# A change to a kernel

A Trainium2 kernel in raw Bass. Each change is traced through the code before it is run; then its result is given, and at the end why.

## The inputs

From the reference program:

~~~python
D_MODEL = 1024
BATCH = 1
SEQ = 512
DEPTH = 2
HEAD_DIM = 64
N_HEADS_A = D_MODEL // (2 * HEAD_DIM)
N_HEADS_B = D_MODEL // (2 * HEAD_DIM)
N_HEADS_C = D_MODEL // (2 * HEAD_DIM)
A_WIDTH = N_HEADS_A * HEAD_DIM
B_WIDTH = N_HEADS_B * HEAD_DIM
HYB_IN = 3 * A_WIDTH + 3 * B_WIDTH + N_HEADS_B
DIFF_QK = 2 * N_HEADS_C * HEAD_DIM
DIFF_V = N_HEADS_C * 2 * HEAD_DIM
D_FF = 2816
CONV_WIDTH = 3
ROPE_THETA = 10000.0
DILATED_PATTERNS = ((128, 1), (512, 4), (2048, 16))
BLOCK_Q = 128
NORM_EPS = 1e-6
SUBLN_EPS = 1e-5
N_EVEN = (DEPTH + 1) // 2
N_ODD = DEPTH // 2
D_MIX = D_MODEL
W_CONV = D_MIX // 4
W_GLA = D_MIX // 4
W_MLA = D_MIX // 4
W_CFM = D_MIX // 4
SC_WIDTH = 3
GLA_HEADS = 4
GLA_DV = W_GLA // GLA_HEADS
GLA_DK = GLA_DV // 2
GLA_LOWRANK = 16
GLA_TAU = 16.0
GLA_CHUNK = 64
MLA_HEADS = 4
MLA_V_DIM = W_MLA // MLA_HEADS
MLA_NOPE = 64
MLA_ROPE = 32
MLA_Q_RANK = 256
MLA_KV_RANK = 128
ROPE_BASE = 10000.0
Q_BLOCK = 128
CFM_WIDTH = 31
FFN_CONV_WIDTH = 3
def setup_inputs(seed=0):
    out = dict(first_inputs(seed))
    for name, value in second_inputs(seed + 1).items():
        if name != "x":
            out[name + "_2"] = value
    return out
def setup_inputs(seed=0):
    import zlib
    import numpy as np
    out = dict(_drawn_inputs(seed))
    spreads = {}
    factors = {'diff_subln': 3.844,
     'ffn_conv_b': 6.098,
     'b_gla_a_2': 8.0,
     'g_gla_head_2': 8.0,
     'g_mla_q_2': 8.0,
     'g_mla_kv_2': 7.305,
     'g_cfm_ln_2': 8.0,
     'b_cfm_ln_2': 8.0,
     'g_branch_2': 5.26}
    for name, (base, spread) in spreads.items():
        noise = np.random.default_rng([zlib.crc32(name.encode()), seed]).standard_normal(out[name].shape)
        drawn = base * np.exp(spread * noise) if base else spread * noise
        out[name] = __import__('jax').numpy.asarray(drawn.astype(out[name].dtype))
    for name, factor in factors.items():
        out[name] = (out[name] * factor).astype(out[name].dtype)
    return out
~~~

## The kernel

This version passes the check below. Parts that the changes do not touch are left out, as marked.

~~~python
import math
from contextlib import ExitStack
import concourse.bass as bass
from concourse import mybir
import numpy as np
F32 = mybir.dt.float32
F32R = mybir.dt.float32r
I32 = mybir.dt.int32
U8 = mybir.dt.uint8
ALU = mybir.AluOpType
ACT = mybir.ActivationFunctionType
P = 128
T = 512
# ... lines 14 to 19 left out
DH = 64
# ... lines 21 to 33 left out
MLA_NOPE, MLA_ROPE = 64, 32
# ... lines 35 to 38 left out
GROUPS = [("hyb_in", B1_IN, W8), ("out0a", KD, KH * P), ("out0b", KD, KH * P), *ffn_groups(0),
          ("diff_in", DIFF_IN, W8), ("out1a", KD, KH * P), ("out1b", KD, KH * P), *ffn_groups(1),
          ("mix_in0", MIX_IN, W8), ("out2a", KD, KH * P), ("out2b", KD, KH * P), *ffn_groups(2),
          ("mix_in1", MIX_IN, W8), ("out3a", KD, KH * P), ("out3b", KD, KH * P), *ffn_groups(3)]
FIRST = {name: sum(t for _, t, _ in GROUPS[:n]) for n, (name, _, _) in enumerate(GROUPS)}
WIDTH = [w for _, t, w in GROUPS for _ in range(t)]
TILES = len(WIDTH)
# ... lines 46 to 53 stand in the diff
    posts = ([("AUP", d) for d in range(2)] + [("VG", j) for j in range(2)] + [("SUMS", d) for d in range(2)]
             + [("UKV", m) for m in range(4)] + [("UQ", m) for m in range(3)] + [("ROT", n) for n in range(2)]
             + [("VM", j) for j in range(2)])
    for unit in range(16):
        for name, at in SUMS_BEFORE.items():
# ... lines 59 to 68 left out
class Index:
    def __init__(self, n, i=None):
        self.n, self.i, self.slot = n, i, n % 2
    def at(self, k):
        return self.n + k if self.i is None else self.n + k + 2 * self.i
    def turn(self, k=0, by=1):
        v = by * (self.n // 2 + k)
        return v if self.i is None else v + by * self.i
    def after(self, k):
        return Index(self.n + k, self.i)
# ... lines 79 to 84 left out
class Link:
    def __init__(self, eng, sem):
        self.eng, self.sem, self.n, self.i, self.per = eng, sem, 0, None, 0
# ... lines 88 to 93 left out
    def mark(self, ins):
        ins.then_inc(self.sem, 1)
        self.n += 1
# ... lines 97 to 105 left out
        self.at, self.n = {}, 0
    def add(self, name, columns):
        self.at[name] = self.n
        self.n += columns
VEC = Vectors()
for _name, _columns in (
# ... lines 112 to 118 left out
        ("cfm_dw", 2 * CFM_W), ("sc_conv", 6), ("gla_b", 2), ("g_head", 2), ("g_q", 2), ("g_kv", 1),
        ("cfm_g", 2), ("cfm_b", 2), ("branch", KD))],
    ("inv_freq", 1), ("quarter", 2),
# ... lines 122 to 129 stand in the diff
def allocate(nc, ctx):
    b = Buffers()
    def sb(name, shape, dtype=F32):
        return ctx.enter_context(nc.sbuf_tensor(name, shape, dtype))
# ... lines 134 to 136 left out
    b.small = sb("small", [P, 16])
    b.lamp = sb("lamp", [P, 4])
# ... lines 139 to 157 left out
    b.sq = sb("sq", [P, 2, T])
# ... lines 159 to 169 left out
    def at(region, name, shape, dtype=F32, offset=0):
        n = int(np.prod(shape[1:]))
        limit = size if region == arena_at else 2 * KD * T
        assert offset + n <= limit, (name, offset + n, limit)
        return nc.alloc_sbuf_tensor_at(name, shape, dtype, offset=region + 4 * offset), (offset + n + 7) // 8 * 8
    b.n_hi, n = at(low_at, "n_hi", [P, KD, T], F32R)
    b.n_lo, _ = at(low_at, "n_lo", [P, KD, T], F32R, n)
# ... lines 177 to 184 left out
    b.heads, _ = at(arena_at, "heads", [P, 16, T], F32R)
    b.qk, n = at(arena_at, "qk", [P, 16, T])
# ... lines 187 to 189 left out
    b.vst, n = at(arena_at, "vst", [P, 2, T], F32, n)
# ... lines 191 to 194 left out
    b.cpad, _ = at(arena_at, "cpad", [P, 2, T + 2 * CPAD], F32, n)
    b.gate_in, _ = at(arena_at, "gate_in", [P, 4, T], F32, mx)
    b.probs2, n = at(arena_at, "probs2", [P, 6, T], F32, mx)
    b.pt2, n = at(arena_at, "pt2", [P, 2, NB, T], F32, n)
    b.scale4, _ = at(arena_at, "scale4", [P, 4, T], F32, n)
    b.decayed, _ = at(arena_at, "decayed", [P, 2, 2, T], F32, M_SB * T)
    b.G, b.X, b.S, b.O = (ctx.enter_context(nc.psum_tensor(f"bank_{x}", [P, 2, T], F32)) for x in "GXSO")
    def sem(name):
        return ctx.enter_context(nc.semaphore(name))
# ... lines 204 to 207 left out
    b.rare_in = sem("rare_in")
# ... lines 209 to 214 left out
    b.gemm_done = sem("gemm_done")
    b.evacuated = sem("evacuated")
    b.dve_order = sem("dve_order")
    b.act_order = sem("act_order")
    b.acc_ready = sem("acc_ready")
    b.last_ready = sem("last_ready")
    b.sum_done = sem("sum_done")
# ... lines 222 to 244 left out
    b.conv_done = sem("conv_done")
    b.silu_done = sem("silu_done")
    b.prod_done = sem("prod_done")
# ... lines 248 to 253 stand in the diff
    b.exped = sem("exped")
    b.scaled = sem("scaled")
    b.pt_ready = sem("pt_ready")
# ... lines 257 to 260 left out
    b.lam = sem("lam")
# ... lines 262 to 264 left out
    b.angle = sem("angle")
# ... lines 266 to 297 left out
    b.x_free = [sem(f"x_free{k}") for k in range(2)]
# ... lines 299 to 307 left out
    return FIRST[name], next(t for n, t, _ in GROUPS if n == name)
def load_tile(sp, b, g, weights, m, width):
    wait(sp, b.lo_ready, g.at(-1))
    sp.dma_start(b.raw[:, g.slot, 0:width], weights[m]).then_inc(b.loaded[g.slot], 16)
X_LOADS = 4
EARLY_TILES = 8
GAINS = VEC.at["conv_w0"]
SQUARE = CONST.at["ident"]
def load_start(sp, b, weights, x, const, vec, lam, glmask, pos):
    def tile(m):
        load_tile(sp, b, Index(m), weights, m, W8)
    per = KD // X_LOADS
    sp.dma_start(b.vec[:, 0:GAINS], vec[:, 0:GAINS]).then_inc(b.gains_in, 16)
    for n in range(X_LOADS):
        rows = slice(n * per, (n + 1) * per)
        sp.dma_start(b.h[:, rows, :], x[rows].rearrange("k p t -> p k t")).then_inc(b.x_in[n], 16)
        if n == 0:
            tile(0)
    tile(1)
    sp.dma_start(b.const[:, SQUARE:], const[:, SQUARE:]).then_inc(b.square_in, 16)
    tile(2)
# ... lines 329 to 347 stand in the diff
    if (tiles - done) % 2:
        load_tile(sp, b, Index(g0 + tiles - 1), weights, tiles - 1, width)
def split_lo(pool, b, g, width):
    pool.wait_ge(b.hi_ready, g.at(1))
    wait(pool, b.gemm_done, g.at(-1))
    pool.tensor_tensor(b.wlo[:, g.slot, 0:width], b.raw[:, g.slot, 0:width], b.whi[:, g.slot, 0:width],
                       ALU.subtract).then_inc(b.lo_ready, 1)
def split_lo_dve(dve, b, g):
    width = WIDTH[g.n]
    dve.wait_ge(b.hi_ready, g.n + 1)
    dve.tensor_tensor(b.wlo[:, g.slot, 0:width], b.raw[:, g.slot, 0:width], b.whi[:, g.slot, 0:width],
                      ALU.subtract).then_inc(b.lo_ready, 1)
def split_lo_group(pool, b, name):
    g0, tiles = group_tiles(name)
# ... lines 362 to 365 left out
    width, done = WIDTH[g0], 0
    if g0 == 0:
        pool.wait_ge(b.lo_ready, 2)
        done = 2
    if name == "diff_in":
        tiles = DVE_SPLITS - g0
# ... lines 372 to 376 left out
def split_hi(act, b, g, width=None):
    if width is None:
        if g.n >= TILES:
            return
        width = WIDTH[g.n]
    act.wait_ge(b.loaded[g.slot], g.turn(1, 16) if g.i is None else 16 * (g.n // 2 + 1) + 16 * g.i)
    wait(act, b.gemm_done, g.at(-1))
    act.activation(b.whi[:, g.slot, 0:width], b.raw[:, g.slot, 0:width], ACT.Copy).then_inc(b.hi_ready, 1)
def take(act, b, g, dst, scale=1.0, lead=True, width=None):
    act.wait_ge(b.gemm_done, g.at(1))
    act.activation(dst, b.G[:, g.slot, :], ACT.Copy, scale=scale).then_inc(b.evacuated, 1)
    if lead:
        split_hi(act, b, g.after(2), width)
def take_scaled(dve, b, g, dst, scale=1.0):
    dve.wait_ge(b.gemm_done, g.at(1))
    dve.scalar_tensor_tensor(dst, b.G[:, g.slot, :], float(scale), b.rstd[:, :], ALU.mult, ALU.mult).then_inc(b.evacuated, 1)
def gemm(pe, b, g, hi, lo, pieces, ready=None, part=None, hi_at=0, lo_at=0):
    if part is None or part[0] == 0:
        pe.wait_ge(b.lo_ready, g.at(1))
        wait(pe, b.evacuated, g.at(-1))
# ... lines 397 to 408 left out
def first_gemms_n(pe, b, g0, nlo, q=None):
# ... lines 410 to 415 left out
def norm_sum(pe, b, q):
    pe.wait_ge(b.acc_ready, q + 1)
    if q == 0:
        pe.matmul(b.S[:, 0, :], b.k["ones"], b.acc[:, :], start=True, stop=True).then_inc(b.sum_done, 1)
    else:
        pe.matmul(b.S[:, 0, :], b.k["ones"], b.acc[:, :], start=True, stop=False)
        pe.wait_ge(b.last_ready, q)
        pe.matmul(b.S[:, 0, :], b.k["ones"], b.sq[:, 0, :], start=False, stop=True).then_inc(b.sum_done, 1)
def rms_scale_act(act, b, link, q):
    exp_and_ln(act)
    act.wait_ge(b.sum_done, q + 1)
    link(act.activation(b.rstd[:, :], b.S[:, 0, :], ACT.Ln, bias=b.eps1, scale=1.0 / D))
    act.activation(b.rstd[:, :], b.rstd[:, :], ACT.Exp, scale=-0.5).then_inc(b.rstd_ready, 1)
# ... lines 429 to 440 left out
        self.n, self.g0, self.gain, self.bias, self.nhi, self.split = n, FIRST[group], gain, bias, nhi, split
        self.narrow, self.plain = group.startswith("out"), n == 0
        self.names = NARROW_ADDS if self.narrow else WIDE_ADDS
        self.before = (n // 2 + n % 2) * len(WIDE_ADDS) + n // 2 * len(NARROW_ADDS)
# ... lines 445 to 455 left out
def norm_tile_pe(pe, b, x, m):
    def first(src, start=False):
# ... lines 458 to 460 left out
    if m == 2:
        pe.wait_ge(b.part_ready, x.n + 1)
        pe.matmul(b.S[:, 0, :], b.k["ones"], b.acc[:, :], start=True, stop=True).then_inc(b.part_summed, 1)
# ... lines 464 to 491 left out
    pe.matmul(b.O[:, 0, :], b.k["ones"], b.h[:, 7, :], start=False, stop=True).then_inc(b.first_moment, 1)
    pe.wait_ge(b.shift_squared, 8 * x.n + 8)
    pe.matmul(b.S[:, 1, :], b.k["ones"], square_at(b, x, 7), start=False, stop=True).then_inc(b.second_moment, 1)
# ... lines 495 to 498 left out
def norm_tile_act(act, b, x, m):
    split_hi(act, b, Index(x.g0 + m + 2))
    if x.plain:
        act.wait_ge(b.evacuated, x.g0 + m + 1)
# ... lines 503 to 506 left out
    if m == 2:
        act.wait_ge(b.part_summed, x.n + 1)
        act.activation(b.mean[:, :], b.S[:, 0, :], ACT.Copy, scale=1.0 / (2 * P)).then_inc(b.shift_ready, 1)
# ... lines 510 to 517 left out
def norm_end_act(act, b, x):
# ... lines 519 to 525 left out
    act.activation(b.rstd[:, :], b.rstd[:, :], ACT.Exp, scale=-0.5).then_inc(b.scale_ready, 1)
# ... lines 527 to 543 left out
    def add(dst, one, two, name, before=None, shifted=0, squared=0):
# ... lines 545 to 626 left out
    g0, tiles = group_tiles(name)
# ... lines 628 to 632 left out
def products_act(act, b, name, gain=None):
    g0, tiles = group_tiles(name)
    width = WIDTH[g0]
    if gain:
        for k in range(tiles):
            split_hi(act, b, Index(g0 + k + 2))
            if k:
                act.wait_ge(b.evacuated, g0 + k)
                gained_hi_act(act, b, gain, k - 1)
        act.wait_ge(b.evacuated, g0 + tiles)
# ... lines 643 to 649 left out
def products_dve(dve, b, name, alpha):
    g0, tiles = group_tiles(name)
    for i, g, g_next in pairs(dve, g0, tiles):
        for s, x in enumerate((g, g_next)):
            h = b.h[:, bass.ds(2 * i + s, 1), :].rearrange("p a t -> p (a t)")
            dve.wait_ge(b.gemm_done, x.at(1))
            dve.scalar_tensor_tensor(h, h, float(alpha), b.G[:, x.slot, :], ALU.mult, ALU.add).then_inc(b.evacuated, 1)
def squared_products_dve(dve, b, link, name, gain, nhi):
    g0, tiles = group_tiles(name)
    link(dve.memset(b.acc[:, :], 0.0))
    for k in range(tiles):
        if k == tiles - 1:
            dve.sem_inc(b.acc_ready, 1)
        h = b.h[:, k, :]
        residual_dve(dve, b, Index(g0 + k), k)
        dve.wait_ge(b.evacuated, g0 + k + 1)
# ... lines 666 to 674 left out
    g0, tiles = group_tiles(name)
# ... lines 676 to 679 left out
def ffn_up_act(act, b, name, c0):
    g0, tiles = group_tiles(name)
# ... lines 682 to 699 left out
    if not scaled:
        act.wait_ge(b.evacuated, g0)
# ... lines 702 to 705 left out
def ffn_up_dve(dve, b, link, name, c0, first, taps_at, bias, gate_w, up_w):
    g0, tiles = group_tiles(name)
# ... lines 708 to 717 left out
    with dve.Fori(0, passes) as i:
# ... lines 719 to 722 left out
        dve.wait_ge(b.evacuated, g.at(1))
# ... lines 724 to 726 left out
        dve.wait_ge(b.evacuated, g.at(2))
# ... lines 728 to 738 left out
    for half, tag in enumerate("ab"):
# ... lines 740 to 747 left out
    for half, tag in enumerate("ab"):
# ... lines 749 to 755 left out
def ffn_dve(dve, b, link, f, gain=None, nhi=0, norm=None):
# ... lines 757 to 760 left out
    for half, tag in enumerate("ab"):
# ... lines 762 to 766 left out
        elif norm:
# ... lines 768 to 772 left out
def transpose_pe(pe, b, g, p, src):
    pe.wait_ge(b.evacuated, g.at(1))
    wait(pe, b.x_free[p.slot], p.turn())
    for j in range(NB):
        mm = pe.transpose(b.X[:, p.slot, j * P:(j + 1) * P], src[:, j * P:(j + 1) * P], b.k["ident"])
    mm.then_inc(b.posted, 1)
def rotate_pe(pe, b, g, p, src, rot):
    pe.wait_ge(b.evacuated, g.at(1))
    wait(pe, b.x_free[p.slot], p.turn())
    pe.matmul(b.X[:, p.slot, :], rot, src, start=True, stop=True).then_inc(b.posted, 1)
def keep_v_dve(dve, b, p, v, f):
# ... lines 784 to 795 stand in the diff
    a = ATT_HYB
    gemm(pe, b, Index(a.g0), b.n_hi, b.n_lo, KD, lambda k: pe.wait_ge(b.nlo_ready, k + 1))
    gemm(pe, b, Index(a.g0 + 1), b.n_hi, b.n_lo, KD, None, range(KD // 2))
# ... lines 799 to 802 left out
def diff_in_pe(pe, b):
    first_gemms_n(pe, b, ATT_DIFF.g0, 24, 2)
    inputs_start_pe(pe, b, ATT_DIFF)
def hyb_in_act(act, b):
    for n in range(1, ATT_HYB.lead):
        split_hi(act, b, Index(ATT_HYB.g0 + n + 2))
def diff_in_act(act, b):
    for n in range(ATT_DIFF.lead):
        split_hi(act, b, Index(ATT_DIFF.g0 + n + 2))
# ... lines 812 to 818 left out
def forget_gate_dve(dve, b, g):
    dve.wait_ge(b.evacuated, g.n + 1)
# ... lines 821 to 824 left out
def forget_log_act(act, b, link):
    act.wait_ge(b.fox, 3)
    link(act.activation(forget(b, 3), forget(b, 2), ACT.Exp, scale=-1.0))
# ... lines 828 to 833 left out
def qk_tile(a, kind, o):
    if a.n == 0:
        return o + (4 if o >= 4 else 0) + (4 if kind == "k" else 0)
    return o + (8 if kind == "k" else 0)
def input_gemm_pe(pe, b, a, n, part=None):
# ... lines 839 to 849 stand in the diff
    if kind == "v":
        take_scaled(dve, b, g, b.vst[:, o % 2, :])
    elif kind == "f":
        take_scaled(dve, b, g, b.ntmp[:, 0, :])
        forget_gate_dve(dve, b, g)
    else:
# ... lines 856 to 866 stand in the diff
            input_gemm_pe(pe, b, a, n)
        if followed(a, n - 1):
            input_follow_pe(pe, b, a, n - 1)
def inputs_start_dve(dve, b, link, a):
    for n in range(a.lead):
        input_take_dve(dve, b, a, n)
        if n and followed(a, n - 1):
# ... lines 874 to 891 left out
    tiles = [(x, o) for o in range(2) for x in "qk"]
# ... lines 893 to 899 left out
def plan_inputs(a, tiles, lead, slices, roped):
    a.tiles, a.lead, a.roped = tiles, lead, roped
    a.parts, a.ends, a.follows = {}, {}, {0: [lead - 1]}
    for at, (n, k) in enumerate((n, k) for n in range(lead, len(tiles)) for k in range(KD)):
# ... lines 904 to 907 left out
        else:
            parts[-1] = (n, range(parts[-1][1][0], k + 1))
        if k == KD - 1:
# ... lines 911 to 925 stand in the diff
        self.heads, self.branches, self.causal, self.per_out = heads, branches, causal, per_out
        self.unit0, self.head0, self.out0 = UNITS0[n], HEADS0[n], OUTS0[n]
# ... lines 928 to 934 left out
        self.masked0 = (0, 64, 128, 144)[n]
        self.posts = post
    def unit(self, u):
        out, r = divmod(u, self.group)
        i = r // self.per_out
        return out * self.per_out + r % self.per_out, NB - 1 - i if self.causal else i
    def keys(self, i):
        return (i + 1 if self.causal else NB) * P
# ... lines 943 to 959 left out
    def small(self, u, branch=0):
# ... lines 961 to 963 left out
def attention_pe(pe, b, a, taken, also=lambda step: None):
    for step in range(a.steps):
        u, w, t = step, step - a.lag - 1, step - a.lag
        if u < a.units:
            h, i = a.unit(u)
            for branch in range(a.branches):
                wait(pe, b.masked, max(a.read(u - 3 + a.branches, branch), a.masked0))
# ... lines 971 to 974 left out
        if 0 <= w < a.units and w % a.group == a.group - 1:
            out, p = w // a.group, Index(a.posts[w])
            heads = range(out * a.per_out, (out + 1) * a.per_out)
            pe.wait_ge(b.x_free[p.slot], p.turn(1))
            taken(out - 1)
            for j in range(NB):
                first = j * P if a.causal else 0
# ... lines 982 to 986 left out
        if 0 <= t < a.units:
# ... lines 988 to 990 left out
            wait(pe, b.x_free[p.slot], p.turn())
            for j in range(a.keys(i) // P):
                mm = pe.transpose(b.X[:, p.slot, j * P:(j + 1) * P], a.probs(b, t)[:, j * P:(j + 1) * P], b.k["ident"])
            mm.then_inc(b.posted, 1)
        also(step)
def attention_act(act, b, a, on_out, also=lambda step: None):
    for step in range(a.steps):
        u, t, w = step, step - a.lag, step - a.lag - 2
        if u < a.units:
            h, i = a.unit(u)
            for branch in range(a.branches):
                act.wait_ge(b.masked, a.read(u, branch))
# ... lines 1003 to 1005 left out
        if 0 <= t < a.units:
            h, i = a.unit(t)
            p = Index(a.posts[t])
            act.wait_ge(b.posted, p.at(1))
# ... lines 1010 to 1013 left out
            act.activation(a.pt(b, h)[:, 0:n, i * P:(i + 1) * P],
                           b.X[:, p.slot, 0:n * P].rearrange("p (j c) -> p j c", j=n), ACT.Copy).then_inc(b.x_free[p.slot], 1)
# ... lines 1016 to 1018 left out
def attention_dve(dve, b, a, link, on_out, also=lambda step: None):
    for step in range(a.steps):
# ... lines 1021 to 1028 left out
        for branch in range(a.branches):
            if u < a.units:
                h, i = a.unit(u)
                if branch == 0:
                    dve.wait_ge(b.scored, a.unit0 + u + 1)
                    if u >= a.buffers:
                        dve.wait_ge(b.posted, a.posts[u - a.buffers] + 1)
                n, s = a.keys(i), a.small(u, branch)
                dve.tensor_tensor_reduce(out=a.probs(b, u, branch)[:, 0:n], in0=a.bank(b, u, branch)[:, 0:n],
                                         in1=a.mask(b, h, i)[:, 0:n], scale=-1.0, scalar=BIG, op0=ALU.add,
                                         op1=ALU.min, accum_out=b.nmax[:, s:s + 1]).then_inc(b.masked, 1)
# ... lines 1040 to 1054 left out
        self.n, self.at, self.nlo = n, at, (8, 32)[n]
# ... lines 1056 to 1060 left out
class HybridPairs:
    def __init__(self, post):
# ... lines 1063 to 1065 left out
        self.g0 = FIRST["hyb_in"]
        plan_inputs(self, HYB_TILES, 4, 6, 4)
        order = []
# ... lines 1069 to 1074 left out
        order = count_posts(self, post, order)
# ... lines 1076 to 1089 left out
    def small(self, u, x):
        return 2 * (u % self.buffers) + x
ATT_HYB = HybridPairs(POST_HYB)
class DifferentialHeads:
    def __init__(self, post):
# ... lines 1095 to 1097 left out
        self.unit0, self.scaled0, self.masked0, self.head0 = UNITS0[1], SCALED0[1], 64, HEADS0[1]
        self.g0 = FIRST["diff_in"]
        plan_inputs(self, DIFF_TILES, 4, 6, 8)
        order = []
# ... lines 1102 to 1107 left out
        order = count_posts(self, post, order)
# ... lines 1109 to 1114 left out
    def small(self, u, branch):
# ... lines 1116 to 1119 left out
ATT_DIFF = DifferentialHeads(POST_DIFF)
def fox_mask(b, o):
    return (b.ntmp, b.mixed)[o % 2]
def qk_ready_pe(pe, b, a, out):
    if out < a.roped:
        pe.wait_ge(b.roped, (0, 8)[a.n] + 2 * out + 2)
    else:
        pe.wait_ge(b.evacuated, a.g0 + a.tiles.index(("k", out)) + 1)
def hyb_scores_pe(pe, b, a, u):
# ... lines 1129 to 1131 left out
    wait(pe, b.masked, 2 * u)
# ... lines 1133 to 1149 left out
def hyb_transposes_pe(pe, b, a, t):
    o, i = a.unit(t)
    for x in range(2):
        p = Index(a.posts[t][x])
        pe.wait_ge(b.scaled, 2 * t + x + 1)
        wait(pe, b.x_free[p.slot], p.turn())
        for j in range(i + 1):
            mm = pe.transpose(b.X[:, p.slot, j * P:(j + 1) * P], b.probs[:, a.small(t, x), j * P:(j + 1) * P], b.k["ident"])
        mm.then_inc(b.posted, 1)
def hyb_fox_pe(pe, b, a, o):
    pe.wait_ge(b.fox, 5)
    for x in range(2):
        p, n = Index(a.fox_posts[o][x]), 2 * o + x - 8
        pe.wait_ge(b.x_free[p.slot], p.turn())
        pe.matmul(b.X[:, p.slot, :], b.k["ident"][0:8, n:n + 1].to_broadcast([8, P]), b.negc[0:8, :],
                  start=True, stop=True).then_inc(b.posted, 1)
# ... lines 1166 to 1195 left out
def hyb_attention_act(act, b, link):
    a, outa = ATT_HYB, FIRST["out0a"]
    for step in range(a.steps):
        u, t, w = step, step - a.lag, step - a.lag - 2
        if u < a.units:
            o, i = a.unit(u)
            for x in range(2):
                act.wait_ge(b.masked, 2 * u + x + 1)
# ... lines 1204 to 1207 left out
        if 0 <= t < a.units:
# ... lines 1209 to 1211 left out
            for x in range(2):
                p = Index(a.posts[t][x])
                act.wait_ge(b.posted, p.at(1))
                act.activation(b.pt[:, x, 0:i + 1, i * P:(i + 1) * P],
                               b.X[:, p.slot, 0:(i + 1) * P].rearrange("p (j c) -> p j c", j=i + 1),
                               ACT.Copy).then_inc(b.x_free[p.slot], 1)
# ... lines 1218 to 1224 left out
        if a.fox_pair(step) is not None:
            for x in range(2):
                p = Index(a.fox_posts[a.fox_pair(step)][x])
                act.wait_ge(b.posted, p.at(1))
                act.activation(fox_mask(b, a.fox_pair(step))[:, x], b.X[:, p.slot, :], ACT.Copy).then_inc(b.x_free[p.slot], 1)
        if 0 <= step - a.out_step < KD:
            split_hi(act, b, Index(outa + step - a.out_step + 2))
def out_second_act(act, b, x):
    for m in range(KD):
        split_hi(act, b, Index(x.b + m + 2))
        act.wait_ge(b.evacuated, x.b + m + 1)
        gained_hi_act(act, b, x.gain, m)
        wait(act, b.resid_summed, x.sums + m - 1)
        act.activation(b.sq[:, (m + 1) % 2, :], b.h[:, m, :], ACT.Square).then_inc(b.resid_squared, 1)
def hyb_attention_dve(dve, b, link):
    a, outa = ATT_HYB, FIRST["out0a"]
    for step in range(a.steps):
# ... lines 1242 to 1248 left out
        for x in range(2):
            if u < a.units:
                o, i = a.unit(u)
                if x == 0:
                    dve.wait_ge(b.scored, u + 1)
                    if u >= a.buffers:
                        dve.wait_ge(b.posted, a.posts[u - a.buffers][1] + 1)
# ... lines 1256 to 1258 left out
                dve.tensor_tensor_reduce(out=b.probs[:, n, 0:keys], in0=b.S[:, x, 0:keys], in1=a.mask(b, o, i, x)[:, 0:keys],
                                         scale=-1.0, scalar=BIG, op0=ALU.add, op1=ALU.min,
                                         accum_out=b.nmax[:, n:n + 1]).then_inc(b.masked, 1)
# ... lines 1262 to 1272 left out
        if 4 * NB <= v < a.units:
# ... lines 1274 to 1277 left out
            dve.wait_ge(b.masked, 2 * v)
# ... lines 1279 to 1286 left out
def residual_dve(dve, b, g, m):
    dve.wait_ge(b.gemm_done, g.n + 1)
    h = b.h[:, m, :]
    dve.tensor_tensor(h, h, b.G[:, g.slot, :], ALU.add).then_inc(b.evacuated, 1)
def out_second_dve(dve, b, link, x):
    link(dve.memset(b.acc[:, :], 0.0))
    for m in range(KD):
        dve.wait_ge(b.evacuated, x.a + m + 1)
# ... lines 1295 to 1297 left out
        if m:
# ... lines 1299 to 1301 left out
            dve.tensor_tensor(b.acc[:, :], b.acc[:, :], b.sq[:, m % 2, :], ALU.add).then_inc(b.resid_summed, 1)
    dve.wait_ge(b.resid_summed, x.sums + KD - 1)
    dve.sem_inc(b.acc_ready, 1)
    gained_lo_dve(dve, b, x.gain, x.gained, KD - 1)
    dve.wait_ge(b.resid_squared, x.squares + KD)
# ... lines 1307 to 1318 stand in the diff
    dve.tensor_scalar(b.small[:, 4:5], b.small[:, 4:5], -LAM_INIT, None, ALU.add).then_inc(b.lam, 1)
    dve.tensor_scalar(v_(b, "subln"), v_(b, "subln"), 1.0 - LAM_INIT, None, ALU.mult).then_inc(b.lam, 1)
    dve.wait_ge(b.lam, 6)
def diff_scores_pe(pe, b, a, u):
# ... lines 1323 to 1325 left out
    if u:
        pe.wait_ge(b.masked, a.masked0 + 2 * u)
    for x in range(2):
        rows = slice(DH * x, DH * x + DH)
        mm = pe.matmul(b.S[:, x, 0:a.keys(i)], b.qk[rows, h, i * P:(i + 1) * P], b.qk[rows, KD + h, 0:a.keys(i)],
# ... lines 1331 to 1340 left out
def diff_transposes_pe(pe, b, a, t):
# ... lines 1342 to 1344 left out
    pe.wait_ge(b.x_free[p.slot], p.turn())
    for j in range(i + 1):
        mm = pe.transpose(b.X[:, p.slot, j * P:(j + 1) * P], b.probs[:, a.small(t, 0), j * P:(j + 1) * P], b.k["ident"])
    mm.then_inc(b.posted, 1)
def head_sum_pe(pe, b, a, h):
    p = Index(a.norm_posts[h])
    pe.wait_ge(b.sub_sq, h + 1)
    pe.wait_ge(b.x_free[p.slot], p.turn())
# ... lines 1353 to 1360 stand in the diff
            diff_scores_pe(pe, b, a, u)
        if 0 <= w < a.units and w % NB == NB - 1:
            diff_values_pe(pe, b, a, w // NB)
# ... lines 1364 to 1371 left out
        if a.normed(step) is not None:
            head_sum_pe(pe, b, a, a.normed(step))
        if step == a.steps - 2:
# ... lines 1375 to 1381 stand in the diff
            h, i = a.unit(u)
            for x in range(2):
                act.wait_ge(b.masked, a.masked0 + 2 * u + x + 1)
                n = a.small(u, x)
                y = b.probs[:, n, 0:a.keys(i)]
                ins = act.activation(y, y, ACT.Exp, bias=b.nmax[:, n:n + 1], scale=-1.0, accum_out=b.den[:, n:n + 1])
            ins.then_inc(b.exped, 1)
        if 0 <= t < a.units:
            h, i = a.unit(t)
            p = Index(a.posts[t])
            act.wait_ge(b.posted, p.at(1))
            if t % NB == 0 and h >= 2:
                act.wait_ge(b.headed, a.head0 + h - 1)
            act.activation(b.pt[:, h % 2, 0:i + 1, i * P:(i + 1) * P],
                           b.X[:, p.slot, 0:(i + 1) * P].rearrange("p (j c) -> p j c", j=i + 1),
                           ACT.Copy).then_inc(b.x_free[p.slot], 1)
# ... lines 1398 to 1409 left out
def head_root_act(act, b, link, a, h):
    p = Index(a.norm_posts[h])
    act.wait_ge(b.posted, p.at(1))
    wait(act, b.sub_tmp, h)
    act.activation(b.mean[:, :], b.X[:, p.slot, :], ACT.Ln, bias=b.eps2, scale=1.0 / P).then_inc(b.x_free[p.slot], 1)
    taken_out(act, b, p)
    act.activation(b.mean[:, :], b.mean[:, :], ACT.Exp, scale=-0.5).then_inc(b.sub_rs, 1)
# ... lines 1417 to 1425 left out
def head_lo_dve(dve, b, h):
    dve.wait_ge(b.nhi_ready, OUT_DIFF.nlo + h + 1)
# ... lines 1428 to 1434 stand in the diff
        if scaling:
            dve.wait_ge(b.exped, a.unit0 + t + 1)
            n = a.small(t, 0)
            r = b.rden[:, n:n + 2]
            link.mark(dve.reciprocal(r, b.den[:, n:n + 2]))
            x, y = (b.probs[:, a.small(t, k), 0:a.keys(a.unit(t)[1])] for k in range(2))
        for k in range(2):
            if u < a.units:
                h, i = a.unit(u)
                if k == 0:
                    dve.wait_ge(b.scored, a.unit0 + u + 1)
                    if u >= a.buffers:
                        dve.wait_ge(b.posted, a.posts[u - a.buffers] + 1)
                n, keys = a.small(u, k), a.keys(i)
                dve.tensor_tensor_reduce(out=b.probs[:, n, 0:keys], in0=b.S[:, k, 0:keys],
                                         in1=b.k["causal"][:, (NB - 1 - i) * P:][:, 0:keys], scale=-1.0, scalar=BIG,
                                         op0=ALU.add, op1=ALU.min, accum_out=b.nmax[:, n:n + 1]).then_inc(b.masked, 1)
# ... lines 1452 to 1474 left out
def rope2_dve(dve, b, link):
    dve.wait_ge(b.vec_in, 16)
    dve.wait_ge(b.rare_in, 16 * RARE_LOADS)
# ... lines 1478 to 1489 left out
    dve.tensor_scalar(b.sin2[:, :], b.mean[:, :], SIN_MAX, -SIN_MAX, ALU.min, ALU.max).then_inc(b.angle, 1)
def rope2_act(act, b):
    act.preload_act_table_set("silu_and_others")
    act.wait_ge(b.angle, 1)
    act.activation(b.cos2[:, :], b.cos2[:, :], ACT.Sin).then_inc(b.rope2, 1)
    act.activation(b.sin2[:, :], b.sin2[:, :], ACT.Sin).then_inc(b.rope2, 1)
FAR = (GLA_LEVELS, GLA_LEVELS + 1)
LEVELS = (*FAR, *range(GLA_LEVELS))
# ... lines 1498 to 1505 left out
SCAN_ACT = sum(u[3] == "act" for u in SCAN)
SCAN_DVE = len(SCAN) - SCAN_ACT
# ... lines 1508 to 1514 left out
def scan_scores_pe(pe, b, l, which):
# ... lines 1516 to 1519 left out
        turn = LEVELS.index(which)
        pe.wait_ge(b.g_op, l * len(LEVELS) + turn + 1)
        k, q = (b.decayed[:, turn % 2, d, :] for d in range(2))
    for first in range(uses[0], uses[-1] + 1, 4):
        part = SCAN[first][2]
        for n in range(first, first + 4):
            if n >= 4:
                who = SCAN[n - 4][3]
                done = l * (SCAN_ACT if who == "act" else SCAN_DVE) + scan_count(n - 3, who)
                pe.wait_ge(b.g_copy_act if who == "act" else b.g_copy_dve, done)
        for j in range(2 if which == FAR[1] else NB):
            for n in range(first, first + 4):
                h = SCAN[n][1]
                out, rows = scan_bank(b, n), slice(GLA_DK * h, GLA_DK * (h + 1))
                if which == FAR[1]:
                    s, t, width = 2 * part + j, 2 * P * (1 - part), 2 * P
                else:
                    s, t, width = j, (j ^ 1 if which == FAR[0] else j) * P, P
# ... lines 1538 to 1545 left out
        at = h * NB * T
# ... lines 1547 to 1564 left out
def scan_decays_dve(dve, b, link, l, turn):
    half = 2 ** LEVELS[turn]
    if turn >= 2:
        dve.wait_ge(b.g_score, l * len(SCAN) + max(n for n, u in enumerate(SCAN) if u[0] == LEVELS[turn - 2]) + 1)
# ... lines 1569 to 1578 left out
def scan_exp_act(act, b, l, turn):
    act.wait_ge(b.g_diff, l * len(LEVELS) + turn + 1)
    x = b.decayed[:, turn % 2, :, :]
    act.activation(x, x, ACT.Exp, scale=1.0 / GLA_TAU).then_inc(b.g_exp, 1)
def gla_pool(pool, b, l):
    for turn in range(len(LEVELS)):
# ... lines 1585 to 1588 left out
    for n, (lev, h, _, _) in enumerate(SCAN):
# ... lines 1590 to 1592 left out
        at = h * NB * T
# ... lines 1594 to 1602 left out
def free_bank(pe, b, p):
    wait(pe, b.x_free[p.slot], p.turn())
def taken_out(eng, b, p):
    eng.wait_ge(b.x_free[p.slot], p.turn(1))
def ones_pe(pe, b, p, ones, tiles):
# ... lines 1608 to 1610 left out
    mm.then_inc(b.posted, 1)
# ... lines 1612 to 1619 left out
TAPS = (9, 3, 3, 1, 1, 1, 1, 1, 1, 1, 4, 4)
def mixer_pe(pe, b, l):
    g0 = FIRST[f"mix_in{l}"]
# ... lines 1623 to 1626 left out
    pe.wait_ge(b.evacuated, g0 + M_GA + 1)
    for d in range(2):
        p, rows = x_at(l, "AUP", d), slice(32 * d, 32 * d + RANK)
        free_bank(pe, b, p)
        pe.matmul(b.X[:, p.slot, :], b.aup[rows, :], b.mx[rows, M_GA, :], start=True, stop=True).then_inc(b.posted, 1)
    for m in range(2, SCAN_TILE):
        tile(m)
    for turn, level in enumerate(LEVELS):
# ... lines 1635 to 1690 left out
        for name, at in SUMS_BEFORE.items():
# ... lines 1692 to 1713 left out
    at = KH * (half == "b")
# ... lines 1715 to 1720 left out
    g0 = FIRST[f"mix_in{l}"]
    for m in range(MIX_IN):
        turn = m - SCAN_TILE
# ... lines 1724 to 1731 left out
    g0 = FIRST[f"mix_in{l}"]
# ... lines 1733 to 1751 left out
    link(act.activation(x, x, ACT.Exp, scale=-1.0))
# ... lines 1753 to 1765 left out
    for turn, level in enumerate(LEVELS):
# ... lines 1767 to 1868 left out
def branch_squares_act(act, b, l, n):
    number, tile = BRANCHES[n]
    done, count = {0: (b.y_a, l + 1), 1: (b.y_b, 2 * (l + 1)), 3: (b.y_d, 2 * (l + 1)), 2: (b.out_taken, 2 + 2 * l)}[number]
# ... lines 1872 to 1889 left out
def branch_scale_dve(dve, b, l, n):
    number, tile = BRANCHES[n]
    dve.wait_ge(b.br_rs, 4 * l + n + 1)
    if n == 1:
        dve.wait_ge(b.posted, x_at(l, "VAR").at(1))
# ... lines 1895 to 1904 left out
def mix_residual_dve(dve, b, g, m, alpha):
    dve.wait_ge(b.gemm_done, g.n + 1)
    h = b.h[:, m, :]
    dve.scalar_tensor_tensor(h, h, float(alpha), b.G[:, g.slot, :], ALU.mult, ALU.add).then_inc(b.evacuated, 1)
# ... lines 1909 to 1912 left out
def mla_rope_dve(dve, b, link, l):
    high = slice(MLA_NOPE, MLA_NOPE + MLA_ROPE)
    for n, x in enumerate((b.mx[:, M_CKV, :], b.mx[:, M_KR, :])):
        p = x_at(l, "ROT", n)
        dve.wait_ge(b.posted, p.at(1))
        dve.tensor_tensor(b.sq[:, p.slot, :], b.X[:, p.slot, :], b.sin2[:, :], ALU.mult).then_inc(b.x_free[p.slot], 1)
        link(dve.tensor_tensor(x, x, b.cos2[:, :], ALU.mult))
        dve.wait_ge(b.x_free[p.slot], p.turn(1))
        for h in range(4):
            rows, dst = (slice(MLA_ROPE * h, MLA_ROPE * (h + 1)), b.mla_q[high, h, :]) if n == 0 else (high, mla_k(b, h)[high])
            ins = dve.tensor_tensor(dst, x[rows], b.sq[rows, p.slot, :], ALU.add)
        ins.then_inc(b.roped, 1)
def mixer_dve(dve, b, link, l):
    g0 = FIRST[f"mix_in{l}"]
# ... lines 1927 to 1944 left out
    def taps(turn):
        first = sum(TAPS[:turn])
        with dve.Fori(0, TAPS[turn]) as i:
            for j in range(2):
                u = b.mx[:, M_A + j, :]
                dve.wait_ge(b.conv_tap[j], l * CFM_W + 1 + first + i)
# ... lines 1951 to 1953 left out
    dve.wait_ge(b.evacuated, g0 + M_A + 2)
# ... lines 1955 to 1961 left out
    for turn, level in enumerate(LEVELS):
# ... lines 1963 to 1966 left out
        if turn == 4:
            for j in range(2):
                p = x_at(l, "VG", j)
                dve.wait_ge(b.posted, p.at(1))
                dve.tensor_copy(b.mx[:, M_GV + j, :], b.X[:, p.slot, :]).then_inc(b.x_free[p.slot], 1)
# ... lines 1972 to 1983 left out
    for j in range(2):
        p = x_at(l, "VM", j)
        dve.wait_ge(b.posted, p.at(1))
        dve.tensor_copy(b.mx[:, M_CQ + j, :], b.X[:, p.slot, :]).then_inc(b.x_free[p.slot], 1)
# ... lines 1988 to 1996 left out
    def also(step):
        if step == 0:
            dve.wait_ge(b.evacuated, g0 + M_SH + 2)
# ... lines 2000 to 2004 left out
        if step == 4:
            dve.wait_ge(b.evacuated, g0 + M_SB + 2)
# ... lines 2007 to 2042 left out
def start_dve(dve, b, link):
# ... lines 2044 to 2060 left out
    dve.sem_inc(b.acc_ready, 1)
def square_buffer(b, k):
    return (b.mixed, b.sq, b.ntmp, b.vst)[k // 2][:, k % 2]
# ... lines 2064 to 2074 left out
def program(nc, x, const, vec, glmask, lam, mixw, pos, weights, out):
    with ExitStack() as ctx:
        b = allocate(nc, ctx)
        block = ctx.enter_context(nc.Block())
        @block.sync
# ... lines 2080 to 2086 stand in the diff
            sp.wait_ge(b.stored, 16 * KD)
        @block.gpsimd
        def _(pool):
            for name, _, _ in GROUPS:
# ... lines 2091 to 2093 left out
                    split_lo_group(pool, b, name)
        @block.tensor
        def _(pe):
# ... lines 2097 to 2102 stand in the diff
            out_second_pe(pe, b, OUT_DIFF)
            ffn_pe(pe, b, 1, 40, 3, NORMS[0])
            for l in range(LAYERS):
# ... lines 2106 to 2108 left out
        def _(act):
            link = Link(act, b.act_order)
            start_act(act, b)
            rms_scale_act(act, b, link, 0)
            hyb_in_act(act, b)
# ... lines 2114 to 2119 stand in the diff
            diff_in_act(act, b)
            diff_attention_act(act, b, link)
            out_second_act(act, b, OUT_DIFF)
# ... lines 2123 to 2129 left out
        def _(dve):
            link = Link(dve, b.dve_order)
            start_dve(dve, b, link)
# ... lines 2133 to 2140 stand in the diff
            diff_in_dve(dve, b, link)
            diff_attention_dve(dve, b, link)
            out_second_dve(dve, b, link, OUT_DIFF)
# ... lines 2144 to 2149 left out
def constant_columns():
    c = np.zeros((P, CONST.n), np.float32)
    def put(name, value):
        c[:, CONST.at[name]:CONST.at[name] + value.shape[1]] = value
# ... lines 2154 to 2172 stand in the diff
    pick[:, 7] = 1.0
    put("pick", pick)
    return c
def level_masks():
    n = np.arange(P)
    return np.stack([(n[:, None] >> (l + 1) == n[None, :] >> (l + 1)) & (n[:, None] >> l != n[None, :] >> l)
                     for l in range(GLA_LEVELS)], axis=1).astype(np.float32)
def weight_tiles(w):
    k, m = w.shape
    return np.ascontiguousarray(w.reshape(k // P, P, m // P, P).transpose(2, 1, 0, 3)).reshape(m // P, P, k)
def columns(w, *parts):
    return np.concatenate([np.zeros((w.shape[0], x), w.dtype) if isinstance(x, int) else w[:, x[0]:x[0] + x[1]]
# ... lines 2185 to 2191 left out
def small_vectors(x):
    c = np.zeros((P, VEC.n), np.float32)
    def put(name, value):
        c[0:value.shape[0], VEC.at[name]:VEC.at[name] + value.shape[1]] = value
# ... lines 2196 to 2221 left out
def hybrid_columns(kind, o):
    width = 512
# ... lines 2224 to 2226 left out
def arrays_of(x):
    w, v = x["hyb_w_in"][0], {}
    v["hyb_in"] = weight_tiles(columns(w, *[part for tile in HYB_TILES for part in hybrid_columns(*tile)]))
    v["diff_in"] = weight_tiles(columns(x["diff_w_qkv"][0], *[("qkv".index(kind) * D + P * o, P) for kind, o in DIFF_TILES]))
    v["out0a"], v["out0b"] = (weight_tiles(half) for half in np.split(x["hyb_w_out"][0], 2))
    v["out1a"], v["out1b"] = (weight_tiles(half) for half in np.split(x["diff_w_out"][0], 2))
    small = []
# ... lines 2234 to 2262 left out
~~~

## The check

Each version is built for the chip and then run in the instruction-level simulator with its race detector on. The run must end, and the outputs must be finite and agree with the reference within bounds. A version can fail by a data race, a semaphore race, a deadlock, NaN or inf, wrong values, a read of memory that it has not written, or a refusal by the build. The simulator fills memory that was never written with NaN and refuses most reads of bytes that still belong to an earlier tile. The race detector takes semaphore waits and drains, with what follows from them, as order. Queue order serves between TensorE's matmuls and transposes, except in the row-tile case below; on another engine it does not order a compute instruction's write after an earlier compute instruction's read, whatever the distance. It also counts as data races, when nothing orders them, two engines on one PSUM bank and 32-partition quadrant, reads included; two matmuls from different row tiles of one tiling mode into one bank and quadrant; and two Pool instructions in which different Q7 cores both read or both write the same 16 partitions, the cores being counted from each operand's start partition. A wait on an engine's compute instruction covers its earlier compute instructions. Most reads of SBUF or PSUM bytes last written under another tensor's name are refused, padding included.

## Change 1, to the kernel above

~~~diff
--- before.py
+++ after.py
@@ -46,8 +46,8 @@
 (M_GA, M_GATE, M_A, M_GK, M_GQ, M_GV, M_CKV, M_CQ, M_KR, M_SC, M_SH, M_SB, M_GG) = (
     0, 1, 3, 5, 6, 7, 9, 10, 12, 13, 15, 17, 19)
 POST_HYB = 0
-POST_DIFF = POST_HYB + 8 + 8 + 64 + 8
-POST_NORM = POST_DIFF + 8 + 16 + 32
+POST_DIFF = POST_HYB + 8 + 64 + 8
+POST_NORM = POST_DIFF + 8 + 32
 POST_MIX = POST_NORM + 8
 SUMS_BEFORE = {"HEAD": 0, "MEAN": 1, "BRANCH0": 4, "BRANCH1": 6, "VAR": 7, "BRANCH2": 12}
 def mixer_posts():
@@ -122,8 +122,7 @@
 ):
     VEC.add(_name, _columns)
 CONST = Vectors()
-for _name, _columns in (("cos", T), ("sin", T), ("dilated", T), ("causal", T), ("ident", P), ("rot64", P),
-                        ("rot32", P), ("ones", P), ("ones64", P), ("pick", 15)):
+for _name, _columns in (("cos", T), ("sin", T), ("dilated", T), ("causal", T), ("ident", P), ("rot32", P), ("ones", P), ("ones64", P), ("pick", 15)):
     CONST.add(_name, _columns)
 class Buffers:
     pass
@@ -248,6 +247,7 @@
     b.act_hi = sem("act_hi")
     b.act_lo = sem("act_lo")
     b.posted = sem("posted")
+    b.turned = [sem(f"turned{k}") for k in range(2)]
     b.roped = sem("roped")
     b.scored = sem("scored")
     b.masked = sem("masked")
@@ -329,19 +329,45 @@
     tile(3)
     sp.dma_start(b.const[:, 0:SQUARE], const[:, 0:SQUARE]).then_inc(b.tables_in, 16)
     tile(4)
+    turn_halves(sp, b, ATT_HYB, 0)
     tile(5)
     sp.dma_start(b.vec[:, GAINS:], vec[:, GAINS:]).then_inc(b.vec_in, 16)
     sp.dma_start(b.mask_in[:, :, :], glmask).then_inc(b.rare_in, 16)
+    turn_halves(sp, b, ATT_HYB, 1)
     tile(6)
+    turn_halves(sp, b, ATT_HYB, 2)
     tile(7)
     sp.dma_start(b.lamp[0:DH, :], lam).then_inc(b.rare_in, 16)
     sp.dma_start(b.posrow[:, :], pos.partition_broadcast(P)).then_inc(b.rare_in, 16)
 RARE_LOADS = 3
-def load_group(sp, b, name, weights):
+def turn_halves(sp, b, a, n):
+    kind, o = a.tiles[n]
+    if kind not in "qk" or o >= a.roped:
+        return
+    x, r = b.qk[:, qk_tile(a, kind, o), :], a.ropes.index(n)
+    s = r % 2
+    sp.wait_ge(b.evacuated, a.g0 + n + 1)
+    if r >= 2:
+        sp.wait_ge(b.roped, a.rope0 + r - 1)
+    elif a.n:
+        sp.wait_ge(b.sum_done, 3)
+    else:
+        sp.wait_ge(b.acc_ready, 1)
+    half = DH // 2
+    for to in range(0, P, half):
+        of = to ^ half
+        sp.dma_start(b.sq[to:to + half, s, :], x[of:of + half]).then_inc(b.turned[s], 16)
+def load_inputs(sp, b, a, names, weights):
+    done = EARLY_TILES if a.n == 0 else 0
+    for m in range(done, len(a.tiles) + TURN_LAG):
+        if m >= TURN_LAG:
+            turn_halves(sp, b, a, m - TURN_LAG)
+        name, at = (names[0], m) if m < len(a.tiles) else (names[1], m - len(a.tiles))
+        load_tile(sp, b, Index(FIRST[name] + at), weights[name], at, WIDTH[FIRST[name]])
+TURN_LAG = 4
+def load_group(sp, b, name, weights, done=0):
     g0, tiles = group_tiles(name)
-    width, done = WIDTH[g0], 0
-    if g0 == 0:
-        done = EARLY_TILES
+    width = WIDTH[g0]
     for i, g, g_next in pairs(sp, g0 + done, tiles - done):
         load_tile(sp, b, g, weights, 2 * i + done, width)
         load_tile(sp, b, g_next, weights, 2 * i + done + 1, width)
@@ -784,12 +810,12 @@
     dve.wait_ge(b.posted, p.at(1))
     dst = v[:, :, bass.ds(f * P, P)]
     dve.tensor_copy(dst, b.X[:, p.slot, :].rearrange("p (j c) -> p j c", j=NB)).then_inc(b.x_free[p.slot], 1)
-def rope_dve(dve, b, link, p, x, cos, sin):
-    dve.wait_ge(b.posted, p.at(1))
-    dve.tensor_tensor(b.sq[:, p.slot, :], b.X[:, p.slot, :], sin, ALU.mult).then_inc(b.x_free[p.slot], 1)
-    link(dve.tensor_tensor(x, x, cos, ALU.mult))
-    dve.wait_ge(b.x_free[p.slot], p.turn(1))
-    dve.tensor_tensor(x, x, b.sq[:, p.slot, :], ALU.add).then_inc(b.roped, 1)
+def rope_dve(dve, b, link, a, r, x, cos, sin):
+    s = r % 2
+    link.mark(dve.tensor_tensor(x, x, cos, ALU.mult))
+    dve.wait_ge(b.turned[s], 64 * ((a.rope0 + r) // 2 + 1))
+    link(dve.tensor_tensor(b.sq[:, s, :], b.sq[:, s, :], sin, ALU.mult))
+    dve.tensor_tensor(x, x, b.sq[:, s, :], ALU.add).then_inc(b.roped, 1)
 def at1(x, n):
     return x[:, n, :] if isinstance(n, int) else x[:, bass.ds(n, 1), :].rearrange("p a t -> p (a t)")
 def hyb_in_pe(pe, b):
@@ -839,11 +865,8 @@
     gemm(pe, b, Index(a.g0 + n), b.n_hi, b.n_lo, KD, None, part)
 def input_follow_pe(pe, b, a, n):
     kind, o = a.tiles[n]
-    g, p = Index(a.g0 + n), Index(a.in_posts[n])
     if kind == "v":
-        transpose_pe(pe, b, g, p, b.vst[:, o % 2, :])
-    else:
-        rotate_pe(pe, b, g, p, b.qk[:, qk_tile(a, kind, o), :], b.k["rot64"])
+        transpose_pe(pe, b, Index(a.g0 + n), Index(a.in_posts[n]), b.vst[:, o % 2, :])
 def input_take_dve(dve, b, a, n):
     kind, o = a.tiles[n]
     g = Index(a.g0 + n)
@@ -856,11 +879,10 @@
         take_scaled(dve, b, g, b.qk[:, qk_tile(a, kind, o), :], DH ** -0.5 if kind == "q" else 1.0)
 def input_follow_dve(dve, b, link, a, n):
     kind, o = a.tiles[n]
-    p = Index(a.in_posts[n])
     if kind == "v":
-        keep_v_dve(dve, b, p, b.v, o)
+        keep_v_dve(dve, b, Index(a.in_posts[n]), b.v, o)
     else:
-        rope_dve(dve, b, link, p, b.qk[:, qk_tile(a, kind, o), :], b.k["cos"], b.k["sin"])
+        rope_dve(dve, b, link, a, a.ropes.index(n), b.qk[:, qk_tile(a, kind, o), :], b.k["cos"], b.k["sin"])
 def inputs_start_pe(pe, b, a):
     for n in range(1, a.lead):
         if n > 1:
@@ -911,15 +933,17 @@
             a.ends.setdefault(step, []).append(n)
             a.follows.setdefault(step + 1, []).append(n)
     a.out_step = max(a.ends)
+    a.ropes = [n for n, (kind, o) in enumerate(tiles) if kind in "qk" and o < roped]
+    a.rope0 = (0, 8)[a.n]
 def followed(a, n):
     kind, o = a.tiles[n]
     return kind == "v" or (kind in "qk" and o < a.roped)
 def follows(a, step):
     return [n for n in a.follows.get(step, ()) if followed(a, n)]
 def count_posts(a, post, order):
-    order = [("in", n) for n in range(a.lead - 1) if followed(a, n)] + order
-    assert len(set(order)) == len(order)
-    a.in_posts = {n: post + order.index(("in", n)) for n in range(len(a.tiles)) if followed(a, n)}
+    order = [x for x in order if x[0] != "in" or a.tiles[x[1]][0] == "v"]
+    assert len(set(order)) == len(order) and all(kind != "v" for kind, _ in a.tiles[:a.lead - 1])
+    a.in_posts = {n: post + order.index(("in", n)) for n, (kind, _) in enumerate(a.tiles) if kind == "v"}
     return order
 class Attention:
     def __init__(self, n, heads, branches, causal, per_out, post):
@@ -1307,12 +1331,15 @@
     dve.sem_inc(b.last_ready, 1)
 def lambda_pe(pe, b):
     pe.wait_ge(b.lam, 1)
-    pe.matmul(b.S[:, 0, 0:2], b.k["ones"][0:DH, :], b.lamp[0:DH, 0:4:2], start=True, stop=True).then_inc(b.lam, 1)
+    pe.wait_ge(b.masked, ATT_DIFF.masked0)
+    pe.matmul(b.S[:, 1, 0:2], b.k["ones"][0:DH, :], b.lamp[0:DH, 0:4:2], start=True, stop=True).then_inc(b.lam, 1)
 def lambda_act(act, b):
     act.wait_ge(b.lam, 2)
-    act.activation(b.small[:, 5:7], b.S[:, 0, 0:2], ACT.Exp).then_inc(b.lam, 1)
+    act.activation(b.small[:, 5:7], b.S[:, 1, 0:2], ACT.Exp).then_inc(b.lam, 1)
+def lambda_first_dve(dve, b):
+    dve.wait_ge(b.rare_in, 16 * RARE_LOADS)
+    dve.tensor_tensor(b.lamp[0:DH, 0:4:2], b.lamp[0:DH, 0:4:2], b.lamp[0:DH, 1:4:2], ALU.mult).then_inc(b.lam, 1)
 def lambda_dve(dve, b):
-    dve.tensor_tensor(b.lamp[0:DH, 0:4:2], b.lamp[0:DH, 0:4:2], b.lamp[0:DH, 1:4:2], ALU.mult).then_inc(b.lam, 1)
     dve.wait_ge(b.lam, 3)
     dve.scalar_tensor_tensor(b.small[:, 4:5], b.small[:, 5:6], -1.0, b.small[:, 6:7], ALU.mult, ALU.add).then_inc(b.lam, 1)
     dve.wait_ge(b.lam, 4)
@@ -1353,8 +1380,6 @@
     pe.matmul(b.X[:, p.slot, :], b.k["ones"], b.mixed[:, h % 2, :], start=True, stop=True).then_inc(b.posted, 1)
 def diff_attention_pe(pe, b):
     a = ATT_DIFF
-    lambda_pe(pe, b)
-    pe.wait_ge(b.lam, 3)
     for step in range(a.steps):
         u, w, t = step, step - a.lag - 1, step - a.lag
         if u < a.units:
@@ -1375,7 +1400,6 @@
             out_part_pe(pe, b, OUT_DIFF, 1, range(KH - 1))
 def diff_attention_act(act, b, link):
     a = ATT_DIFF
-    lambda_act(act, b)
     for step in range(a.steps):
         u, t = step, step - a.lag
         if u < a.units:
@@ -1428,7 +1452,6 @@
     dve.tensor_tensor(b.heads[:, KD + h, :], b.ntmp[:, h % 2, :], b.heads[:, h, :], ALU.subtract).then_inc(b.nlo_ready, 1)
 def diff_attention_dve(dve, b, link):
     a = ATT_DIFF
-    lambda_dve(dve, b)
     for step in range(a.steps):
         u, t = step, step - a.lag + 1
         scaling = 0 <= t < a.units
@@ -2080,7 +2103,11 @@
         def _(sp):
             load_start(sp, b, weights["hyb_in"], x, const, vec, lam, glmask, pos)
             for name, _, _ in GROUPS:
-                load_group(sp, b, name, weights[name])
+                if name.endswith("_in") and name[0] in "hd":
+                    a, after = (ATT_HYB, "out0a") if name == "hyb_in" else (ATT_DIFF, "out1a")
+                    load_inputs(sp, b, a, (name, after), weights)
+                else:
+                    load_group(sp, b, name, weights[name], TURN_LAG if name in ("out0a", "out1a") else 0)
             for k in range(KD):
                 sp.wait_ge(b.h_ready, 8 * 4 + k + 1)
                 sp.dma_start(out[k], b.h[:, k, :]).then_inc(b.stored, 16)
@@ -2097,6 +2124,7 @@
             hyb_in_pe(pe, b)
             hyb_attention_pe(pe, b)
             out_second_pe(pe, b, OUT_HYB)
+            lambda_pe(pe, b)
             ffn_pe(pe, b, 0, 16, 1)
             diff_in_pe(pe, b)
             diff_attention_pe(pe, b)
@@ -2114,6 +2142,7 @@
             hyb_attention_act(act, b, link)
             out_second_act(act, b, OUT_HYB)
             rms_scale_act(act, b, link, 1)
+            lambda_act(act, b)
             rope2_act(act, b)
             ffn_act(act, b, 0, "attn_norm1")
             rms_scale_act(act, b, link, 2)
@@ -2133,8 +2162,10 @@
             dve.wait_ge(b.rstd_ready, 1)
             hyb_in_dve(dve, b, link)
             hyb_attention_dve(dve, b, link)
+            lambda_first_dve(dve, b)
             out_second_dve(dve, b, link, OUT_HYB)
             rope2_dve(dve, b, link)
+            lambda_dve(dve, b)
             dve.wait_ge(b.rstd_ready, 2)
             ffn_dve(dve, b, link, 0, "attn_norm1", 24)
             dve.wait_ge(b.rstd_ready, 3)
@@ -2154,19 +2185,18 @@
     inv = 1.0 / (np.float32(10000.0) ** (np.arange(0, DH, 2, dtype=np.float32) / np.float32(DH)))
     angle = (inv[np.arange(P) % (DH // 2)][:, None] * np.arange(T, dtype=np.float32)[None, :]).astype(np.float32)
     put("cos", np.cos(angle))
-    put("sin", np.sin(angle))
+    put("sin", np.where(np.arange(P)[:, None] % DH < DH // 2, -np.sin(angle), np.sin(angle)))
     distance = (T - P + np.arange(P))[:, None] - np.arange(T)[None, :]
     count = sum(((distance >= 0) & (distance <= window) & (distance % dilation == 0)).astype(int)
                 for window, dilation in ((128, 1), (512, 4), (2048, 16)))
     put("dilated", np.where(count > 0, np.log(np.maximum(count, 1)), NEG))
     put("causal", np.where(distance >= 0, 0.0, NEG))
     put("ident", np.eye(P))
-    for name, width in (("rot64", DH), ("rot32", MLA_ROPE)):
-        rot = np.zeros((P, P))
-        for o in range(P):
-            first = o % width < width // 2
-            rot[o + width // 2 if first else o - width // 2, o] = -1.0 if first else 1.0
-        put(name, rot)
+    rot, width = np.zeros((P, P)), MLA_ROPE
+    for o in range(P):
+        first = o % width < width // 2
+        rot[o + width // 2 if first else o - width // 2, o] = -1.0 if first else 1.0
+    put("rot32", rot)
     put("ones", np.ones((P, P)))
     put("ones64", np.kron(np.eye(2), np.ones((DH, DH))))
     pick = np.zeros((P, 15))
~~~

### Trace

1. The hunks in order.
 - `POST_DIFF` and `POST_NORM` shrink, moving the `posted` numbering and X slots.
 - `rot64` leaves `CONST`.
 - Two `turned` semaphores are added.
 - `load_start` gains `turn_halves` for hybrid tiles 0, 1 and 2.
 - `turn_halves` is new: four 32-partition DMAs, `b.qk` to `b.sq[:, s]`. `load_inputs` is also new, and `load_group` takes `done`.
 - `rope_dve` drops its X read and waits on `turned[s]`.
 - `input_follow_pe` and `input_follow_dve` keep posts only for "v".
 - `plan_inputs` adds `ropes` and `rope0`; `count_posts` filters.
 - The lambda work moves before the first FFN, with its product in `b.S[:, 1, 0:2]`.
 - The sync, PE, ACT and DVE programs follow suit.
 - The host `sin` table gets signs, and only `rot32` is built.

2. Post counts. The hybrid part had 8 rope posts, 8 v posts, 64 transposes and 8 fox posts. Removing ropes leaves 8 + 64 + 8 = 80, which is the new expression. The differential part, its 8 norm posts apart, had 8 v, 16 ropes and 32 transposes; 8 + 32 = 40 remains. Both differences are even, so later slot parity is kept. The X frees of the ropes go together with the posts, since `rope_dve` no longer increments `x_free`.

3. Is the half swap right in value? For `to` = 0, 32, 64, 96, `to ^ 32` gives 32, 0, 96, 64. The old matrix gave `-x[o+32]` in a first half and `+x[o-32]` in a second. The new sine is negative where `o % 64 < 32`, so the product agrees. Each DMA keeps partitions in dim 0, F32 to F32, SBUF to SBUF, which HWDGE may do.

4. Counts on `turned`. Each rope r posts 4 × 16 = 64 to `turned[r % 2]`. Hybrid r = 0 and 1 wait for 64, r = 2 for 128, r = 7 for 256. Differential r = 0 with `rope0` = 8 waits for 64 × 5 = 320, and r = 15 for 64 × 12 = 768. Could a later rope's DMAs fill an earlier count? For r >= 2, rope r is issued only after `roped >= rope0 + r - 1`, the increment of rope r-2, whose DVE stream already passed the earlier turned wait; the differential part's first two wait instead for `sum_done >= 3`, which comes after DVE's hybrid ropes. No partial count mixes.

5. Destination reuse in `b.sq`. Rope r-2's final add reads `b.sq[:, s]` and increments `roped`; the SP waits for precisely that before writing the slot again. For hybrid r < 2, `acc_ready >= 1` follows the start reductions. For the differential part `sum_done >= 3` follows the matmul that reads `b.sq[:, 0]`, and the accumulation before it. Those writes into `sq` are ordered by the printed lines.

6. Source of the swap. The SP runs `sp.wait_ge(b.evacuated, a.g0 + n + 1)`, then reads `x[of:of + half]` in `b.qk`. The write of x by `take_scaled` is therefore complete before the read. What keeps x unchanged until the four DMAs have read it?

7. DVE side, hybrid rope 0 (tile n = 0, s = 0). `inputs_start_dve` takes tile 0, then tile 1, then follows tile 0. The first instruction there is
 `link.mark(dve.tensor_tensor(x, x, cos, ALU.mult))`,
 which overwrites all 128 partitions of x in place. Only after it comes
 `dve.wait_ge(b.turned[s], 64 * ((a.rope0 + r) // 2 + 1))`.
 The old code first waited for `posted`, meaning that PE had read x. That wait went away with the rotation and the replacement stands after the overwrite.

8. Does anything earlier close it? `mark` adds only a `dve_order` increment. Before the multiply, DVE has waited on `gemm_done` for tiles 0 and 1. PE's gemm of tile 1 rests on `lo_ready`, split from load 1, which the SP issued well before `turn_halves(sp, b, ATT_HYB, 0)`; it implies nothing about the swap DMAs. Issue order would not serve either: the Trainium skill's DMA page says in "Two DMAs through the same engine are not ordered" that the completion semaphore is the ordering available. The DMA read and the DVE write share only the predecessor `evacuated`, so nothing orders them.

9. A middle and a last trip. Hybrid rope 4: DVE's earlier waits cover rope 3's `turned[1]` and rope 2's `turned[0]`, not rope 4's DMAs; the multiply comes first again. Differential rope 15 repeats it: the wait for 768 follows the in-place multiply. The finding holds for every roped tile that gets `turn_halves`. If DVE wins, the DMA carries `x * cos` rather than x, giving wrong rotations as well.

10. Remaining SP order. Loads run about four tiles ahead, so waiting for `evacuated` of tile n does not starve tiles up to n+3. `out0a` starts at tile 4 after `load_inputs` fetched 0 to 3, with its own width. Hybrid tile 3 gets no `turn_halves`: `load_start` stops at 2 and `load_inputs` begins with m = 8, n = 4. If tile 3 is roped, DVE would wait for ever; the completed `HYB_TILES` is left out, so this stays open.

11. Lambda. Increments come in the order DVE 1, PE 2, ACT 3, then DVE 4 onward. PE writes S bank 1 only after `masked >= 64`, hence after hybrid's last mask read. ACT reads it after `lam >= 2`; the later differential scores follow a norm whose ACT work sits behind that read. This move closes.

12. The certain fault on the printed lines is the unordered pair in steps 7 and 8, reached at the very first rope, before any wait that a missing tile 3 could block. The race detector should report the DVE in-place write of `b.qk` against the swap DMA's read. A hang from tile 3 ranks below it, resting on unprinted lines.

Verdict before the run: it fails with a data race (chance of passing: 4 in 100).

### Result

The version failed with a data race.

~~~text
RaceCondition: Single-core race (core 0)
READ(qk_62) without proper synchronization with prior op WRITE(qk_62) which is DVE instruction #24, but this READ is only synchronized with DVE instructions through #23.
Prior Instruction I-12626 : DVE TensorScalarPtr wait:S[gemm_done]>=1 out=[dt.float32@qk_62_set:[[8192, 128], [1, 512]]] in=[dt.float32@bank_G_set:[[1024, 128], [1, 512]], 0.125, dt.float32@rstd_set:[[512, 128], [1, 512]]] op0=AluOpType.mult reverse0=False op1=AluOpType.mult reverse1=False apply_transpose=False is_tensor_scalar_addr=False is_scalar_tensor_tensor=True is_tensor_tensor_scan=False negate_second_output=False  update:S[evacuated]++1
Current Instruction I-12629 : DVE TensorTensor out=[dt.float32@qk_62_set:[[8192, 128], [1, 512]]] in=[dt.float32@qk_62_set:[[8192, 128], [1, 512]], dt.float32@const_set:[[2575, 128], [1, 512]]] op=AluOpType.mult  update:S[dve_order]++1
~~~

## Trying a fix

The message pairs two DVE accesses, not the DMA and DVE of steps 7 and 8. Prior I-12626, DVE #24, is `take_scaled` writing q tile 0 of `qk_62` after `gemm_done` >= 1, scaled by 0.125. Current I-12629 is the cosine multiply in `rope_dve`, synchronized only through #23. The old `posted` wait supplied both orders: PE had waited for `evacuated`, then read x. The change put the `turned` wait after the multiply. Repair needs a wait, before that multiply, implying both the completed take and the completed swap reads. The full `turned` count does: SP waits for `evacuated` before issuing the four DMAs. Step 10's gap is also mended: no call covers hybrid tile 3, likely roped; `turn_halves` returns if it is not.

~~~diff
--- before.py
+++ after.py
@@ -338,4 +338,5 @@
     turn_halves(sp, b, ATT_HYB, 2)
     tile(7)
+    turn_halves(sp, b, ATT_HYB, 3)
     sp.dma_start(b.lamp[0:DH, :], lam).then_inc(b.rare_in, 16)
     sp.dma_start(b.posrow[:, :], pos.partition_broadcast(P)).then_inc(b.rare_in, 16)
@@ -813,6 +814,6 @@
 def rope_dve(dve, b, link, a, r, x, cos, sin):
     s = r % 2
+    dve.wait_ge(b.turned[s], 64 * ((a.rope0 + r) // 2 + 1))
     link.mark(dve.tensor_tensor(x, x, cos, ALU.mult))
-    dve.wait_ge(b.turned[s], 64 * ((a.rope0 + r) // 2 + 1))
     link(dve.tensor_tensor(b.sq[:, s, :], b.sq[:, s, :], sin, ALU.mult))
     dve.tensor_tensor(x, x, b.sq[:, s, :], ALU.add).then_inc(b.roped, 1)
~~~

The chain `evacuated`, SP, four DMAs, `turned`, DVE now orders the multiply after both the take and the swap reads, for every roped tile. If tile 3 is rope 3, its DMAs need `evacuated` >= 4 and `roped` >= 2; DVE reaches both without any load past tile 7, and `turned[1]` then reaches 128. The remaining risk is a hidden second fault: a `b.sq` user or table wait in left-out lines, or the moved lambda work. Chance of passing: 77 in 100.

The patched version passed the check.

The pass confirms the moved wait; the patched version was not run on a chip. It cures the fault: the full count orders the multiply after both the take and the swap reads. The cosine multiply now starts only after the four DMAs have finished; that order is needed, since it overwrites what they read. The added call for hybrid tile 3 was not tested alone, and its need, like "DVE reaches both without any load past tile 7", rests on left-out lines.

## Why change 1 failed

By the message and the check, DVE queue order does not order a read after DVE's own earlier write; the `posted` wait had supplied that order. The Trainium skill's Vector engine page says DRAIN does not make such a read safe, but one intervening op removed the stale read. Tile 1's take intervenes, so this pair may survive on a chip. Nothing orders the overwrite after the swap reads either, so on a chip the DMAs could carry `x * cos` in place of x.

The trace in hindsight. Step 7 found the misplaced wait that decided the case. The reported pair is different, though: steps 6 to 8 follow the DMA read against the DVE write and never ask whether the multiply's own read of x is ordered after `take_scaled`.

Step 12 is false in "should report the DVE in-place write of `b.qk` against the swap DMA's read": the message pairs a DVE write with a DVE read. The DMA pair is real in the code, but this message does not report it. Step 8 is also false where it says that the DMA read and the DVE write "share only the predecessor `evacuated`": of the two, only the SP waits on `evacuated`, and no DVE wait before the multiply covers `take_scaled`.

Step 5 overstates "ordered by the printed lines": most of `start_dve` is left out. Step 10's missing tile 3 rests on the left-out `HYB_TILES`. The patched version adds `turn_halves(sp, b, ATT_HYB, 3)` together with the moved wait, so its pass does not show whether the gap was a second fault; it likely was. The counts in steps 2 and 4 recompute correctly.

To carry over. When a wait is replaced or moved below an op, check every order that it gave that op, among them its write against reads elsewhere, and its read against earlier writes of the operand, those of its own engine included.
